# A change to a kernel

A Trainium2 kernel in raw Bass. Each change is traced through the code before it is run; then its result is given, and at the end why.

## The inputs

From the reference program:

~~~python
D_MODEL = 1024
BATCH = 1
SEQ = 256
DEPTH = 2
GRID_W = 64
CTX_LEN = 256
D_FF = 2816
MIX_W = D_MODEL
A_W = MIX_W // 2
B_W = MIX_W - A_W
GMLP_GROUPS = 4
GMLP_CH = A_W // GMLP_GROUPS
GMLP_CHUNK = 128
HGRN_HEADS = 4
HGRN_K = B_W // HGRN_HEADS
HGRN_V = B_W // HGRN_HEADS
HGRN_CHUNK = 64
IN_W = 2 * A_W + 5 * B_W
N_MOD = 9
EPS = 1e-6
POS_THETA = 10000.0
_first_inputs = first_inputs
_narrow_inputs = first_inputs
HEAD_DIM = 128
BLOCK = 128
NEG_INF = -1e30
RET_HEADS = D_MODEL // 256
RET_DK = 128
RET_DV = 256
RET_CHUNK = 128
RET_THETA = 10000.0
SWA_HEADS = D_MODEL // HEAD_DIM
SWA_KV_HEADS = 2
WINDOW = 128
T5_BUCKETS = 32
T5_MAX_DIST = 128
AX_HEADS = D_MODEL // HEAD_DIM
AX_KV_HEADS = 2
AX_THETA = 10000.0
D_FF_2 = 4 * D_MODEL
N_EVEN = (DEPTH + 1) // 2
N_ODD = DEPTH // 2
RET_Q = RET_HEADS * RET_DK
RET_V = RET_HEADS * RET_DV
SWA_Q = SWA_HEADS * HEAD_DIM
SWA_KV = SWA_KV_HEADS * HEAD_DIM
EVEN_IN = 2 * RET_Q + 2 * RET_V + SWA_Q + 2 * SWA_KV
def setup_inputs(seed=0):
    out = dict(first_inputs(seed))
    for name, value in second_inputs(seed + 1).items():
        if name != "x":
            out[name + "_2"] = value
    return out
def setup_inputs(seed=0):
    import zlib
    import numpy as np
    out = dict(_drawn_inputs(seed))
    spreads = {}
    factors = {'norm_mix_2': 3.181,
     'ret_norm_2': 8.0,
     'swa_q_norm_2': 8.0,
     'swa_k_norm_2': 8.0,
     'swa_sink_2': 8.0,
     't5_table_2': 4.087,
     'ax_q_norm_2': 8.0,
     'ax_k_norm_2': 8.0,
     'norm_mlp_2': 3.478}
    for name, (base, spread) in spreads.items():
        noise = np.random.default_rng([zlib.crc32(name.encode()), seed]).standard_normal(out[name].shape)
        drawn = base * np.exp(spread * noise) if base else spread * noise
        out[name] = __import__('jax').numpy.asarray(drawn.astype(out[name].dtype))
    for name, factor in factors.items():
        out[name] = (out[name] * factor).astype(out[name].dtype)
    return out
~~~

## The kernel

This version passes the check below. Parts that the changes do not touch are left out, as marked.

~~~python
from contextlib import ExitStack
import numpy as np
import concourse.bass as bass
from concourse import mybir
from concourse.alu_op_type import AluOpType as ALU
F32 = mybir.dt.float32
F32R = mybir.dt.float32r
U8 = mybir.dt.uint8
ACT = mybir.ActivationFunctionType
AXX = mybir.AxisListType.X
P = 128
D = 1024
KB = D // P
# ... lines 14 to 22 left out
ADA_START = 16
# ... lines 24 to 36 left out
    PRM[_name] = _at
    _at += _n
PRM_N = _at
def plan_slots():
    plan, slot, unit, ada = [], 0, 0, ADA_START
    def phase(kind, slots, units, rate=0, **more):
        nonlocal slot, unit, ada
        plan.append(dict(kind=kind, slot=slot, slots=slots, unit=unit, units=units, ada=ada, rate=rate, **more))
        slot += slots
        unit += units
        ada += min(rate * slots, ADA_UNITS - ada)
    norm = 0
    def do_norm(**more):
        nonlocal norm
# ... lines 51 to 56 stand in the diff
            do_norm(gain=("g_ffn1", "g_ffn2")[which], layer=l, mods=(0 + 6 * which, 1 + 6 * which), tokens=tokens,
                    first=(l == 0 and which == 0))
        for t, nb in enumerate(THIRDS):
            if l + which == 2 and t:
# ... lines 61 to 74 stand in the diff
        do_norm(gain="g_mix", layer=l, mods=(3, 4), tokens=both, first=False)
        phase("w_in", 14, 14, 1, tokens=lat, layer=l)
        plan.append(dict(kind="mixer", layer=l, unit=unit))
        plan.append(dict(kind="gate", layer=l, mod=5, half=False, ada=ada))
        phase("down", 4, 4, tokens=lat, kin=8, gate=5, layer=l, per=1, first=True)
        ffn(l, 1, 1 if l == 0 else 0, lat)
    assert ada == ADA_UNITS, ada
    def do_late_norm(gain, l, final=False):
        plan.append(dict(kind="late_norm", gain=gain, layer=l, final=final))
    for l in range(2):
        do_late_norm("g_mix2", l, final=(l == 0))
        phase("in_even" if l == 0 else "in_odd", 18 if l == 0 else 6, 18 if l == 0 else 6, tokens=256, layer=l)
        phase("down", 8 if l == 0 else 4, 4, tokens=256, kin=8, gate=None, layer=l, per=2 if l == 0 else 1, first=True,
              by_half=(l == 0), by_pair=(l == 1))
        do_late_norm("g_mlp2", l)
        for h in range(2):
            phase("mlp_up", 8, 8, tokens=256, layer=l)
            phase("down", 8, 4, tokens=256, kin=8, gate=None, layer=l, per=2, first=(h == 0))
    for this, after in zip(plan, plan[1:] + [dict(kind=None)]):
        this["squares"] = this["kind"] == "down" and after["kind"] == "norm"
        this["feeds"] = after if this["kind"] == "down" and after["kind"] == "late_norm" else None
        after["fed_by"] = this
    for this in plan:
        if this["kind"] == "norm":
            this["by_stream"] = this["tokens"] == 512 and not this["first"]
    for this, after in zip(plan, plan[1:] + [dict(kind=None)]):
        this["ends_by_stream"] = after.get("by_stream", False)
        after["begins_by_stream"] = this.get("by_stream", False)
    held = None
    for this in plan:
        if this.get("rate"):
            this["turns"], held = held, (None if this["kind"] == "w_in" or this["ends_by_stream"] else this)
    for before, this in zip(plan, plan[1:]):
        this["late"] = before if before["kind"] == "late_norm" else None
    return plan, slot
PLAN, SLOTS = plan_slots()
END_UNIT = PLAN[-1]["unit"] + PLAN[-1]["units"]
# ... lines 112 to 166 left out
class Tally:
    def __init__(self, eng):
        self.eng, self.n, self.squares = eng, {}, 0
    def at(self, sem):
        return self.n.get(id(sem), 0)
    def skip(self, sem, by=1):
        self.n[id(sem)] = self.at(sem) + by
    def take(self, sem, by=1):
        self.skip(sem, by)
        self.eng.wait_ge(sem, self.at(sem))
def build(nc, T):
    ctx = ExitStack()
    with ctx:
        base = [nc.sbuf_base + (-nc.sbuf_base) % 64]
        def place(name, shape, dt=F32, at=None):
            size = int(np.prod(shape[1:])) * (1 if dt == U8 else 4)
            if at is None:
# ... lines 184 to 194 left out
        X = place("X", [P, KB, 512])
        aH, aG, aZ, aT = room(32768), room(32768), room(57344), room(8192)
        HH = place("HH", [P, KB, 512], F32R, aH)
        HL = place("HL", [P, KB, 512], F32R, aH + 16384)
# ... lines 199 to 208 left out
        RSTD = place("RSTD", [P, 512])
        S2 = place("S2", [P, 2, 512], F32, aT)
        T2 = place("T2", [P, 2, 512], F32, aT + 4096)
# ... lines 212 to 221 left out
        MODS = place("MODS", [P, 9, KB, 2])
# ... lines 223 to 231 left out
        SM = place("SM", [P, 5, 16])
        QS = place("QS", [P, 16])
# ... lines 234 to 246 left out
        V, I = Ztm[:, 0], Ztm[:, 3]
# ... lines 248 to 308 left out
        t_ready, hh_ready, h_ready = sem("t_ready"), sem("hh_ready"), sem("h_ready")
# ... lines 310 to 340 left out
        def repeat(eng, n, body, loop=True, first=0):
            if loop and n > first + 1:
                with eng.Fori(first, n) as i:
                    body(i)
            else:
                for i in range(first, n):
                    body(i)
# ... lines 348 to 388 left out
        def _(sp):
# ... lines 390 to 398 left out
            sp.dma_start(X[:, :, 0:NL], T["x"].rearrange("(k p) t -> p k t", p=P)).then_inc(x_landed, 16)
            sp.dma_start(X[:, :, NL:2 * NL], T["ctx"].rearrange("(k p) t -> p k t", p=P)).then_inc(ctx_landed, 16)
# ... lines 401 to 436 left out
            for ph in PLAN:
# ... lines 438 to 441 left out
                if "slots" in ph:
                    def body(it, ph=ph, first=False):
                        for j in range(2):
                            slot = it * 2 + (ph["slot"] + j)
                            if behind_mixer(ph) and it == 1 and j == 0:
                                sp.wait_ge(osum_ready, 4 if ph["layer"] == 0 else 6)
# ... lines 448 to 451 left out
                            if ph["kind"] == "w_in" and ph["layer"] == 1 and it == 1 and j == 0:
                                bounds(ph)
                            if behind_mixer(ph) and ph["layer"] == 1 and it == 1 and j == 1:
# ... lines 455 to 457 left out
                    if ph["slot"] == 0:
                        body(0, first=True)
                    repeat(sp, ph["slots"] // 2, body, loop=ph["kind"] != "w_in" and not behind_mixer(ph), first=int(ph["slot"] == 0))
                if ph["kind"] == "gate" and ph["layer"] == 0 and ph["mod"] == 8:
# ... lines 462 to 465 left out
            sp.dma_start(T["out"].rearrange("(k p) t -> p k t", p=P), X[:, :, 0:NL]).then_inc(out_done, 16)
            sp.wait_ge(out_done, 16)
        @block.tensor
        def _(pe):
# ... lines 470 to 499 left out
            def ada_behind(ph, it, j):
                if j == 0 and has_ada(ph, it):
# ... lines 502 to 504 left out
                    if it == 0 and ph["turns"]:
                        ada_finish(ph["turns"], int(PLAN[PLAN.index(ph) - 1]["kind"] == "gate"))
                if j == 1 and ph["kind"] == "w_in" and it == ada_its(ph) - 1:
                    ada_finish(ph)
            def fm_slot(slot, par, j, N, src_hi, src_lo, nk=KB, start=True, stop=True, each=None, k0=0):
                for kb in range(k0, nk):
                    slot_half(slot, kb)
                    if each is not None:
# ... lines 513 to 518 left out
            def tm_slot(slot, par, j, blocks, rows, each=None):
                per, (h_hi, h_lo) = blocks // 2, rows
                for r in range(per):
                    for kb in range(KB):
                        if r == 0:
                            slot_half(slot, kb)
                            if each is not None:
                                each(kb)
                        for m in range(2):
                            tb = per * m + r
# ... lines 529 to 537 left out
            def norm(ph):
                N = ph["tokens"]
# ... lines 540 to 544 left out
                if ph.get("mods"):
                    n.skip(mods_read, 4 if ph["first"] else 1)
            def unit_sums(ph, u):
                for kb in (2 * u, 2 * u + 1):
                    column_sums(bank(4)[:, 0:ph["tokens"]], kb == 0, bool(ph["feeds"]) and kb == KB - 1, ph["tokens"])
                    if ph["feeds"] and ph["feeds"]["final"]:
                        column_sums(bank(6)[:, 0:ph["tokens"]], kb == 0, kb == KB - 1, ph["tokens"])
# ... lines 552 to 564 left out
            def units_by_stream(ph):
                kin = ph["kin"]
                def part(u, s, ms=(0, 1)):
                    j, t = u % 2, streams(512)[s][1]
                    for m in ms:
                        w = slice(P * m, P * m + P)
                        for kb in range(kin):
                            if s == 1 and m == 0:
                                slot_half(ph["slot"] + u, kb)
                            mm = three(bank(2 * (1 - s) + j)[:, NL * m:NL * m + NL], WH[:, j, kb, w], WL[:, j, kb, w],
                                       GH[:, kb, t], GL[:, kb, t], kb == 0, kb == kin - 1)
# ... lines 576 to 578 left out
                if ph["rate"]:
# ... lines 580 to 582 left out
                if ph["rate"]:
                    ada_finish(ph)
                pe.wait_ge(bank_read[1], 2 + ph["unit"] + BANK_CREDIT)
                part(2, 0, (0,))
                part_sums(3, 1)
                part(2, 0, (1,)).then_inc(mm_done, 1)
                part(3, 0).then_inc(mm_done, 1)
                part_sums(2, 0)
            def factor_columns():
                pe.wait_ge(r_ready, n.at(r_ready) + 1)
                n.skip(r_ready)
                for tb in range(2):
                    mm = pe.matmul(bank(5)[:, 2 * tb:2 * tb + 2], RSTD[0:1, P * tb:P * tb + P], ones[0:1, 0:2],
                                   start=True, stop=True)
                mm.then_inc(rcol_mm, 1)
            def weights_phase(ph, normed, before):
# ... lines 599 to 604 stand in the diff
                g_step = 2 if before in ("even", "odd") else 1
                gbase = n.at(gl_ready) - g_blocks // g_step
                def g_block(kb):
                    if kb % g_step == 0:
                        pe.wait_ge(gl_ready, gbase + kb // g_step + 1)
                def body(it, begins=False, first=False):
                    for j in range(2):
                        slot = it * 2 + (ph["slot"] + j)
                        pe.wait_ge(bank_read[j], it * 2 + (ph["unit"] + BANK_CREDIT))
                        each = h_block if normed and j == 0 else None
                        if ph["slot"] == 0 and j == 0 and first:
                            def each(kb):
                                inside_first_slot(kb)
# ... lines 618 to 628 left out
                        elif kind == "down":
                            g_hi, g_lo = (G2H, G2L) if ph["gate"] is None else (GH, GL)
                            mm = fm_slot(slot, j, j, N, lambda kb: g_hi[:, kb, 0:N], lambda kb: g_lo[:, kb, 0:N],
                                         nk=ph["kin"], each=g_block if j == 0 else None,
                                         k0=4 if behind_mixer(ph) and not 2 * it + j > 1 else 0)
# ... lines 634 to 640 left out
                        if begins and j == 0:
                            if ph["late"]["fed_by"].get("by_pair"):
# ... lines 643 to 648 left out
                        if ph["rate"]:
# ... lines 650 to 656 left out
                def pair_by_stream():
                    def block(j, s, kb):
# ... lines 659 to 661 left out
                        if j == 0:
                            pe.wait_ge(h_ready, hbase + KB * (1 - s) + kb + 1)
                        for m in range(2):
                            if kind == "w_in":
                                tok = slice(P * (2 * s + m), P * (2 * s + m) + P)
                                mm = three(bank(2 * j + m)[:, t], HH[:, kb, tok], HL[:, kb, tok], WH[:, j, kb, :], WL[:, j, kb, :],
                                           kb == 0, kb == KB - 1)
                            else:
                                w = slice(P * m, P * m + P)
                                mm = three(bank(2 * j + m)[:, t], WH[:, j, kb, w], WL[:, j, kb, w], HH[:, kb, t], HL[:, kb, t],
# ... lines 672 to 685 left out
                    for j in range(2):
# ... lines 687 to 689 left out
                        if ph["rate"]:
# ... lines 691 to 757 left out
                if ph.get("by_half"):
# ... lines 759 to 788 left out
            def spatial_gate(ph, i):
                if i not in (10, 12):
                    return
                if i == 10:
                    pe.wait_ge(ws_landed, 32 * (ph["layer"] + 1))
                    n.take(dve_to_pe)
                for g in ((0, 1, 2) if i == 10 else (3,)):
                    if g == 3:
                        pe.wait_ge(gate_read, ph["layer"] + 1)
# ... lines 798 to 801 left out
            def mixer(ph):
# ... lines 803 to 901 left out
                down = PLAN[PLAN.index(ph) + 2]
# ... lines 903 to 1037 left out
            def pair_turn(blocks):
                pe.matmul(bank(7), rot_ax, Z2[:, blocks, :], start=True, stop=True).then_inc(turned_ready, 1)
# ... lines 1040 to 1083 left out
            def inside_slot(ph, i):
                first = PLAN.index(ph) if ph["kind"] == "in_odd" else PLAN.index(ph) - 1
                def evicted(k):
                    pe.wait_ge(bank_read[k % 2], PLAN[first]["unit"] + 2 * (k // 2) + 2 + BANK_CREDIT)
# ... lines 1088 to 1187 left out
        def _(act):
# ... lines 1189 to 1203 left out
            def square(dst_n, src, scale=1.0):
                if n.squares >= 2:
                    act.wait_ge(sq_used, n.squares - 1)
                act.activation(S2[:, n.squares % 2, 0:dst_n], src, ACT.Square, scale=scale).then_inc(sq_ready, 1)
# ... lines 1208 to 1220 left out
            def norm_by_stream(ph):
                down = ph["fed_by"]
                def squares(u, s):
                    t = streams(512)[s][1]
                    act.wait_ge(bank_read[1 - s], down["unit"] + BANK_CREDIT + 2 + u - 1)
# ... lines 1226 to 1236 left out
                def high(s, kbs):
                    t = streams(512)[s][1]
                    for kb in kbs:
                        n.take(t_ready)
                        act.activation(HH[:, kb, t], T2[:, kb % 2, t], ACT.Identity,
                                       bias=MODS[:, ph["mods"][0], kb, s:s + 1]).then_inc(hh_ready, 1)
# ... lines 1243 to 1254 left out
            def first_root(s):
                t = streams(512)[s][1]
                n.take(var_ready)
                act.activation(RSTD[:, t], RSTD[:, t], ACT.Sqrt).then_inc(std_ready, 1)
# ... lines 1259 to 1263 left out
            def norm(ph):
                N = ph["tokens"]
                if ph["by_stream"]:
                    return norm_by_stream(ph)
                if ph["first"]:
                    act.activation(RSTD[:, 0:1], PR[:, PRM["sel"]:PRM["sel"] + 1], ACT.Sqrt)
                    quarters = S2[:].rearrange("p a (b t) -> p (a b) t", b=2)
                    for s, t in streams(N):
                        if s:
                            act.wait_ge(ctx_landed, 16)
                        for kb in range(KB):
# ... lines 1275 to 1278 left out
                            act.activation(quarters[:, kb % 4, :], X[:, kb, t], ACT.Square).then_inc(sq_ready, 1)
# ... lines 1280 to 1286 left out
                else:
                    n.take(var_ready)
                    act.activation(RSTD[:, 0:N], RSTD[:, 0:N], ACT.Sqrt).then_inc(std_ready, 1)
                for kb in range(KB):
                    n.take(t_ready)
                    for s, t in streams(N):
                        ins = act.activation(HH[:, kb, t], T2[:, kb % 2, t], ACT.Identity,
                                             bias=MODS[:, ph["mods"][0], kb, s:s + 1])
                    ins.then_inc(hh_ready, 1)
# ... lines 1296 to 1302 left out
            def shifted_up(ph):
                u0, before = ph["unit"] + BANK_CREDIT, n.at(shifted_t)
                def body(it, begins=False):
# ... lines 1306 to 1308 left out
                    for m in range(2):
                        act.wait_ge(bank_read[0], it * 2 + (u0 + m + 1))
                        act.activation(S2[:, m, 0:NL], T2[:, m, NL:2 * NL], ACT.Silu, bias=SHIFTED[:, m:m + 1])\
                            .then_inc(shifted_s, 1)
                    after_slot(ph, it, 1, 2)
                    for m in range(2):
                        act.wait_ge(shifted_t, it * 2 + (before + m + 1))
                        act.activation(blk(GH, it * 2 + m, slice(0, NL)), T2[:, m, 0:NL], ACT.Copy).then_inc(gh_ready, 1)
                if ph["late"]:
                    body(0, True)
                repeat(act, ph["slots"] // 2, body, first=int(bool(ph["late"])))
                n.skip(shifted_t, ph["slots"])
            def ffn_up(ph):
                if ph["shifted"]:
                    return shifted_up(ph)
                N = ph["tokens"]
                u0 = ph["unit"] + BANK_CREDIT
                def body(it):
# ... lines 1327 to 1331 left out
                    for m in range(2):
                        act.wait_ge(bank_read[1], it * 2 + (u0 + m + 1))
                        act.activation(blk(GH, it * 2 + m, slice(0, N)), T2[:, m, 0:N], ACT.Copy).then_inc(gh_ready, 1)
                repeat(act, ph["slots"] // 2, body)
            def late_root(ph):
                n.take(var_ready)
                r = RSTD[:, 0:2 * NL if ph["final"] else NL]
                act.activation(r, r, ACT.Sqrt).then_inc(std_ready, 1)
            def mlp_up(ph):
                before = n.at(dve_to_act)
                def body(it, begins=False):
# ... lines 1343 to 1351 left out
                if ph["late"]:
                    body(0, True)
                repeat(act, ph["slots"] // 2, body, first=int(bool(ph["late"])))
                n.skip(dve_to_act, 2 * ph["slots"])
            def feeding_down(ph):
                N, per, late = ph["tokens"], ph["per"], ph["feeds"]
                if ph.get("by_pair"):
# ... lines 1359 to 1361 left out
                    for u in range(4):
                        for kb in (2 * u, 2 * u + 1):
                            act.wait_ge(bank_read[u // 2], ph["unit"] + BANK_CREDIT + 2 * (u % 2) + kb % 2 + 1)
                            act.activation(H2H[:, kb, :], X[:, kb, 0:N], ACT.Copy, scale=late_gain(late, kb)).then_inc(hh_ready, 1)
                        if u == 3:
                            after_slot(ph, 0, 3, 4)
                        for kb in (2 * u, 2 * u + 1):
                            square(N, X[:, kb, 0:N])
                    return
                if ph.get("by_half"):
# ... lines 1372 to 1377 left out
                for u in range(4):
                    it, v = u // 2, u % 2
                    for s in range(per * v, per * v + per - 1):
                        if not ph.get("by_half"):
                            after_slot(ph, it, s, 2 * per)
                    for m in range(2):
                        kb = 2 * u + m
                        act.wait_ge(bank_read[v], 2 * it + ph["unit"] + BANK_CREDIT + m + 1)
                        if kb == 0 and late.get("mods"):
                            act.activation(HH[:, :, N:N + 2], MODS[:, late["mods"][0]], ACT.Copy).then_inc(hh_ready, 1)
                        act.activation(fed_rows(late)[0][:, kb, 0:N], X[:, kb, 0:N], ACT.Copy, scale=late_gain(late, kb))\
                            .then_inc(hh_ready, 1)
                    if ph.get("by_half"):
                        after_slot(ph, 0, 4 + u, 8)
                    else:
                        after_slot(ph, it, per * v + per - 1, 2 * per)
                    for m in range(2):
                        kb = 2 * u + m
                        g = PRM["g_final"] + kb
                        if u < 3:
                            ins = added_square(X[:, kb, 0:N], slice(0, N))
                            if late["final"]:
                                ins = added_square(X[:, kb, 0:N], slice(N, 2 * N), scale=PR[:, g:g + 1])
                            add_square(ins)
                        else:
                            if m == 0:
                                act.wait_ge(acc_used, n.at(acc_ready))
                            square(N, X[:, kb, 0:N])
                            if late["final"]:
                                square(N, X[:, kb, 0:N], scale=PR[:, g:g + 1])
            def down(ph):
                if ph["feeds"]:
                    return feeding_down(ph)
                N, sq0 = ph["tokens"], n.squares
# ... lines 1412 to 1417 stand in the diff
                            for m in range(2):
                                if ph["ends_by_stream"]:
                                    add_square(added_square(X[:, 2 * v + m, 0:N], slice(0, N)))
                                    continue
                                act.wait_ge(sq_used, it * 4 + (sq0 + 2 * v + m - 1))
                                act.activation(S2[:, (sq0 + m) % 2, 0:N], blk(X, it * 4 + (2 * v + m), slice(0, N)), ACT.Square)\
# ... lines 1424 to 1430 stand in the diff
                N, l = ph["tokens"], ph["layer"]
                if l == 0:
                    act.wait_ge(bias_stored, 16)
                    act.wait_ge(bounds_stored, 16)
                for i in range(14):
                    if i < 13:
                        after_slot(ph, i // 2, i % 2, 2)
                    else:
                        act.wait_ge(mm_done, ph["slot"] + 14)
                    j, which = i % 2, i // 2
                    for m in range(2):
                        b = bank(2 * j + m)
                        if which < 4:
                            per = token_major(ph, i) // 2
                            blocks = slice(m, 4, 2) if i < 2 else slice(per * m, per * m + per)
                            out = Ztm[:, (which + 1) % 4, blocks, 256 * j:256 * j + 256]
                            ins = act.activation(out, b[:, 0:256 * per].rearrange("p (a f) -> p a f", a=per),
                                                 ACT.Gelu_apprx_tanh if which == 3 else ACT.Copy)
                        else:
                            dst, f = {4: (U, ACT.Gelu_apprx_tanh), 5: (Q, ACT.Silu), 6: (OG, ACT.Silu)}[which]
# ... lines 1451 to 1453 left out
            def in_proj(ph):
                for i in range(ph["slots"]):
# ... lines 1456 to 1459 left out
                    if token_major(ph, i):
                        act.wait_ge(rcol_ready, ph["layer"] + 1)
                        for m in range(2):
                            act.activation(Z2[:, 2 * i + m, :], bank(2 * j + m)[:, 0:NL], ACT.Copy, scale=RCOL[:, m:m + 1])\
# ... lines 1464 to 1468 left out
            def behind_pair_slot(ph, i):
# ... lines 1470 to 1479 left out
                def exps(p):
                    n.take(dve_to_act)
                    for i in range(4 * p, 4 * p + 4):
                        h, b = i // 2, i % 2
                        ins = act.activation(SBO[:, h, b, :], bank(4 + h % 2)[:, NL * b:NL * b + NL], ACT.Exp,
                                             scale=QS[:, i:i + 1], bias=SM[:, 1, i:i + 1], accum_out=SM[:, 3, i:i + 1])
# ... lines 1486 to 1523 left out
            def behind_slot(ph, i):
# ... lines 1525 to 1536 left out
                def exps(heads):
                    for i in range(2 * heads[0], 2 * heads[-1] + 2):
                        ins = act.activation(SB_[:, i // 2, i % 2, :], SB_[:, i // 2, i % 2, :], ACT.Exp, bias=SM[:, 1, i:i + 1],
# ... lines 1540 to 1600 left out
            def prepare(ph, i):
                l, N = ph["layer"], ph["tokens"]
                if i in (1, 4):
# ... lines 1604 to 1608 left out
                    act.activation(LF[d][:], LF[d][:], ACT.Ln, bias=1.0).then_inc(act_to_dve, 1)
# ... lines 1610 to 1613 left out
                if i in (3, 7) and l == 1:
# ... lines 1615 to 1617 left out
                    act.activation(T8[:], T8[:], ACT.Ln, bias=1.0).then_inc(act_to_dve, 1)
# ... lines 1619 to 1622 left out
                if i in (11, 12):
                    for g in ((0, 1) if i == 11 else (2, 3)):
                        n.take(dve_to_act)
                        act.activation(GH[:, g, 0:N], T2[:, g % 2, 0:N], ACT.Copy).then_inc(gh_ready, 1)
# ... lines 1627 to 1630 left out
            def mixer(ph):
# ... lines 1632 to 1684 left out
                for h in range(4):
                    n.take(dve_to_act)
                    act.activation(GH[:, 4 + h, 0:N], T2[:, h % 2, 0:N], ACT.Copy).then_inc(gh_ready, 1)
            def decays(ph):
                part = ph["part"]
                if part == 1:
# ... lines 1691 to 1693 left out
                    act.activation(LG[:, 1, :], LG[:, 1, :], ACT.Ln, bias=1.0).then_inc(act_to_dve, 1)
# ... lines 1695 to 1734 left out
        def _(dve):
# ... lines 1736 to 1759 left out
            def gate(ph):
# ... lines 1761 to 1771 left out
            def modulations(ph):
                l, mods = ph["layer"], ph["mods"]
# ... lines 1774 to 1781 left out
            def norm(ph):
                N, l = ph["tokens"], ph.get("layer", 0)
                mods = ph.get("mods")
# ... lines 1785 to 1798 left out
                if ph["first"]:
                    for s, t in streams(N):
                        n.take(sq_used, KB)
                        dve.tensor_scalar(RSTD[:, t], bank(4 - s)[:, 0:NL], 1.0 / D, EPS, ALU.mult, ALU.add).then_inc(var_ready, 1)
# ... lines 1803 to 1810 left out
                if hbase:
                    dve.wait_ge(h_ready, hbase)
                def scaled(kb):
                    if kb >= 2:
                        dve.wait_ge(h_ready, hbase + kb - 1)
                    for s, t in streams(N):
                        a = MODS[:, mods[1], kb, s:s + 1]
                        ins = dve.scalar_tensor_tensor(T2[:, kb % 2, t], X[:, kb, t], a, (bank(4) if ph["first"] else RSTD)[:, t],
                                                       ALU.mult, ALU.mult)
                    ins.then_inc(t_ready, 1)
                def lower(kb):
# ... lines 1822 to 1825 left out
                    ins.then_inc(h_ready, 1)
# ... lines 1827 to 1842 left out
            def norm_by_stream(ph):
                down, shift, scale = ph["fed_by"], ph["mods"][0], ph["mods"][1]
# ... lines 1845 to 1849 left out
                        ins = dve.scalar_tensor_tensor(X[:, kb, t], b[:, NL * m:NL * m + NL], MODS[:, down["gate"], kb, s:s + 1],
                                                       X[:, kb, t], ALU.mult, ALU.add)
# ... lines 1852 to 1860 left out
                def scaled(s, kb):
                    t = streams(512)[s][1]
                    if kb >= 2:
                        dve.wait_ge(h_ready, hbase + KB * (1 - s) + kb - 1)
                    dve.scalar_tensor_tensor(T2[:, kb % 2, t], X[:, kb, t], MODS[:, scale, kb, s:s + 1], bank(6)[:, t],
                                             ALU.mult, ALU.mult).then_inc(t_ready, 1)
                def lower(s, kb):
                    t = streams(512)[s][1]
                    n.take(hh_ready)
                    dve.scalar_tensor_tensor(HL[:, kb, t], T2[:, kb % 2, t], MODS[:, shift, kb, s:s + 1],
                                             HH[:, kb, t].bitcast(F32), ALU.add, ALU.subtract).then_inc(h_ready, 1)
# ... lines 1872 to 1883 left out
                dve.wait_ge(h_ready, hbase)
                inverse(1)
                scaled(1, 0)
                dve.wait_ge(mm_done, down["slot"] + 3)
                evict(2, 0)
                after_slot(down, 1, 0, 2)
                for kb in range(KB):
# ... lines 1891 to 1895 left out
                    if kb == 4:
                        dve.wait_ge(mm_done, down["slot"] + 4)
# ... lines 1898 to 1906 left out
            def setup(ph):
# ... lines 1908 to 1912 left out
                dve.tensor_tensor(p1, lb[:, :, 1], kept, ALU.subtract).then_inc(dve_to_act, 1)
# ... lines 1914 to 1935 left out
            def ffn_up(ph):
# ... lines 1937 to 1940 left out
                def body(it):
# ... lines 1942 to 1949 left out
                    for m in range(2):
                        dve.wait_ge(gh_ready, it * 2 + (g0 + m + 1))
                        rest(blk(GL, it * 2 + m, slice(0, N)), T2[:, m, 0:N], blk(GH, it * 2 + m, slice(0, N)))\
                            .then_inc(gl_ready, 1)
                repeat(dve, ph["slots"] // 2, body)
                if ph["rate"]:
# ... lines 1956 to 1958 left out
            def shifted_up(ph):
# ... lines 1960 to 1963 left out
                def body(it, begins=False):
# ... lines 1965 to 1969 left out
                    for m in range(2):
                        dve.tensor_tensor(T2[:, m, NL:2 * NL], bank(m)[:, 0:NL], RSTD[:, 0:NL], ALU.mult)\
# ... lines 1972 to 1976 left out
                    for m in range(2):
                        dve.tensor_tensor(T2[:, m, 0:NL], bank(2 + m)[:, 0:NL], RSTD[:, 0:NL], ALU.mult).then_inc(bank_read[1], 1)
                    for m in range(2):
                        t = T2[:, m, 0:NL]
# ... lines 1981 to 1984 left out
                    for m in range(2):
                        dve.wait_ge(gh_ready, it * 2 + (g0 + m + 1))
                        rest(blk(GL, it * 2 + m, slice(0, NL)), T2[:, m, 0:NL], blk(GH, it * 2 + m, slice(0, NL))).then_inc(gl_ready, 1)
                if late:
                    body(0, True)
                repeat(dve, ph["slots"] // 2, body, first=int(bool(late)))
# ... lines 1991 to 2003 left out
            def late_mean(ph):
                sums = 2 if adds_squares(ph["fed_by"]) else KB
                n.take(sq_used, 2 * sums if ph["final"] else sums)
                r = RSTD[:, 0:NL]
                if ph["final"]:
                    r1 = RSTD[:, NL:2 * NL]
# ... lines 2010 to 2014 left out
            def late_inverse(ph):
                n.take(std_ready)
                r = RSTD[:, 0:NL]
                dve.reciprocal(r, r).then_inc(r_ready, 1)
                n.take(r_ready)
            def mlp_up(ph):
# ... lines 2021 to 2024 left out
                def body(it, begins=False):
                    for j in range(2):
# ... lines 2027 to 2031 left out
                        for m in range(2):
                            dve.wait_ge(gh_ready, it * 4 + (g0 + 2 * j + m - 3))
                            dve.wait_ge(gl_ready, it * 4 + (l0 + 2 * j + m - 3))
                            dve.scalar_tensor_tensor(S2[:, m, c], bank(2 * j + m)[:, 0:NL], 0.0, RSTD[:, 0:NL],
                                                     ALU.max, ALU.mult).then_inc(bank_read[j], 1)
                        for m in range(2):
                            dve.wait_ge(bank_read[j], it * 2 + (u0 + m + 1))
                            dve.tensor_tensor(T2[:, m, c], S2[:, m, c], S2[:, m, c], ALU.mult).then_inc(dve_to_act, 1)
                        for m in range(2):
                            b = it * 4 + (2 * j + m)
                            dve.wait_ge(gh_ready, it * 4 + (g0 + 2 * j + m + 1))
                            rest(blk(G2L, b, slice(0, NL)), T2[:, m, c], blk(G2H, b, slice(0, NL))).then_inc(gl_ready, 1)
                if late:
                    body(0, True)
                repeat(dve, ph["slots"] // 2, body, first=int(bool(late)))
                n.skip(gh_ready, 2 * ph["slots"])
                n.skip(gl_ready, 2 * ph["slots"])
            def feeding_down(ph):
                N, per, late = ph["tokens"], ph["per"], ph["feeds"]
                if ph.get("by_pair"):
# ... lines 2052 to 2057 left out
                    for u in range(4):
# ... lines 2059 to 2062 left out
                        for m in range(2):
                            x = X[:, 2 * u + m, 0:N]
                            dve.tensor_tensor(x, bank(u)[:, NL * m:NL * m + NL], x, ALU.add).then_inc(bank_read[u // 2], 1)
                        for kb in (2 * u, 2 * u + 1):
                            n.take(hh_ready)
                            dve.scalar_tensor_tensor(H2L[:, kb, :], X[:, kb, 0:N], late_gain(late, kb), H2H[:, kb, :].bitcast(F32),
                                                     ALU.mult, ALU.subtract).then_inc(h_ready, 1)
                    after_slot(ph, 0, 3, 4)
                    n.skip(h_ready, KB)
                    return
                if ph.get("by_half"):
# ... lines 2074 to 2076 left out
                if late.get("mods"):
                    modulations(late)
                for u in range(4):
                    it, v = u // 2, u % 2
                    for s in range(per * v, per * v + per - 1):
                        if not ph.get("by_half"):
                            after_slot(ph, it, s, 2 * per)
                    if u:
                        add_unit(u == 1, slice(0, 2 * N if late["final"] else N))
                    dve.wait_ge(mm_done, ph["slot"] + (5 + u if ph.get("by_half") else per * (u + 1)))
                    b0 = unit_bank(u) if ph.get("by_half") else 2 * v
                    for m in range(2):
                        kb = 2 * u + m
                        x, b = X[:, kb, 0:N], bank(b0 + m)[:, 0:N]
                        if ph["gate"] is None:
                            ins = dve.tensor_tensor(x, b, x, ALU.add)
                        else:
                            ins = dve.scalar_tensor_tensor(x, b, MODS[:, ph["gate"], kb, 0:1], x, ALU.mult, ALU.add)
                        ins.then_inc(bank_read[v], 1)
                    for m in range(2):
                        kb = 2 * u + m
                        high, low = fed_rows(late)
                        if kb == 0 and late.get("mods"):
                            n.take(hh_ready)
                            rest(low[:, :, N:N + 2], MODS[:, late["mods"][0]], high[:, :, N:N + 2])
                        n.take(hh_ready)
                        dve.scalar_tensor_tensor(low[:, kb, 0:N], X[:, kb, 0:N], late_gain(late, kb), high[:, kb, 0:N].bitcast(F32),
                                                 ALU.mult, ALU.subtract).then_inc(h_ready, 1)
                    if ph.get("by_half"):
                        after_slot(ph, 0, 4 + u, 8)
# ... lines 2107 to 2112 stand in the diff
                N, per = ph["tokens"], ph["per"]
                def body(it):
                    for v in range(2):
                        for s in range(per):
# ... lines 2117 to 2122 stand in the diff
                                x = blk(X, it * 4 + (2 * v + m), t)
                                if ph["gate"] is None:
                                    ins = dve.tensor_tensor(x, bank(2 * v + m)[:, t], x, ALU.add)
                                else:
                                    a = MODS[:, ph["gate"], bass.ds(it * 4 + (2 * v + m), 1), s:s + 1]\
                                        .rearrange("p a s -> p (a s)")
                                    ins = dve.scalar_tensor_tensor(x, bank(2 * v + m)[:, t], a, x, ALU.mult, ALU.add)
# ... lines 2130 to 2136 stand in the diff
                for i in range(ph["slots"]):
                    if i < 13:
                        after_slot(ph, i // 2, i % 2, 2)
                    if i == 2 * ada_its(ph) - 2:
                        rows_copy(ph)
                    prepare(ph, i)
            def in_proj(ph):
                late = ph["late"]
                if ph["kind"] == "in_odd":
                    n.skip(score_read, 2)
                    angles()
                late_mean(late)
                for i in range(ph["slots"]):
# ... lines 2150 to 2153 left out
                    if not token_major(ph, i):
                        dve.wait_ge(mm_done, ph["slot"] + i + 1)
                        for m in range(2):
                            dve.tensor_tensor(Z2[:, 2 * i + m, :], bank(2 * j + m)[:, 0:NL], RSTD[:, 0:NL], ALU.mult)\
# ... lines 2158 to 2160 left out
                    if i == 2:
                        dve.wait_ge(rcol_mm, ph["layer"] + 1)
                        dve.tensor_copy(RCOL[:], bank(5)[:, 0:4:2]).then_inc(rcol_ready, 1)
                    if late["final"] and i == 1:
                        r1 = RSTD[:, NL:2 * NL]
                        link(dve.reciprocal(r1, r1))
                    if late["final"] and 3 <= i < 7:
                        for kb in (2 * i - 6, 2 * i - 5):
                            g = PRM["g_final"] + kb
                            dve.scalar_tensor_tensor(X[:, kb, 0:NL], X[:, kb, 0:NL], PR[:, g:g + 1], RSTD[:, NL:2 * NL],
# ... lines 2171 to 2182 left out
            def behind_pair_slot(i):
                def rope(blocks, k):
                    z = Z2[:, blocks, :]
# ... lines 2186 to 2263 left out
            def behind_slot(i):
# ... lines 2265 to 2273 left out
                def maxima(half):
# ... lines 2275 to 2279 left out
                    dve.tensor_tensor(SM[:, 2, c], sink[:, c], SM[:, 0, c], ALU.subtract)
# ... lines 2281 to 2391 left out
            def prepare(ph, i):
                l, N = ph["layer"], ph["tokens"]
                tbs = N // P
                if i in (1, 4):
# ... lines 2396 to 2398 left out
                    dve.tensor_tensor(KK[:, d], LF[d][:], KK[:, d], ALU.subtract).then_inc(dve_to_act, 1)
# ... lines 2400 to 2449 left out
            def mixer(ph):
# ... lines 2451 to 2562 left out
                def lower(h):
                    n.take(gh_ready)
                    rest(GL[:, 4 + h, 0:N], T2[:, h % 2, 0:N], GH[:, 4 + h, 0:N]).then_inc(gl_ready, 1)
# ... lines 2566 to 2597 left out
    def slots(w, cols, k0=0, k1=None):
# ... lines 2599 to 2608 left out
        for nb in THIRDS:
# ... lines 2610 to 2675 left out
~~~

## The check

Each version is built for the chip and then run in the instruction-level simulator with its race detector on. The run must end, and the outputs must be finite and agree with the reference within bounds. A version can fail by a data race, a semaphore race, a deadlock, NaN or inf, wrong values, a read of memory that it has not written, or a refusal by the build. The simulator fills memory that was never written with NaN and refuses most reads of bytes that still belong to an earlier tile.

## Change 1, to the kernel above

~~~diff
--- before.py
+++ after.py
@@ -51,6 +51,7 @@
         plan.append(dict(kind="norm", index=norm, slot=slot, unit=unit, ada=ada, **more))
         norm += 1
     def ffn(l, which, rate, tokens):
+        at = len(plan)
         if l + which == 2:
             plan.append(dict(kind="late_norm", gain="g_ffn2", layer=l, final=False, mods=(6, 7), ada=ada))
         else:
@@ -61,14 +62,16 @@
                 plan.append(dict(kind="decays", part=2 * t - 1))
             if l + which == 0 and t:
                 plan.append(dict(kind=("", "setup_loads", "setup")[t]))
-            phase("ffn_up", nb, nb, rate, tokens=tokens, blocks=nb, layer=l, third=t, shifted=(l + which == 2))
+            phase("ffn_up", nb, nb, rate, tokens=tokens, blocks=nb, layer=l, third=t, shifted=(l + which == 2 and t == 0),
+                  renewed=(l + which == 2 and t == 1))
             if l + which == 0 and t == 2:
                 plan.append(dict(kind="bounds"))
             if t == 0:
                 plan.append(dict(kind="gate", layer=l, mod=2 + 6 * which, half=True, ada=ada))
             if l + which == 2:
                 plan.append(dict(kind="decays", part=2 * t))
-            phase("down", 4, 4, rate, tokens=tokens, kin=nb, gate=2 + 6 * which, layer=l, per=1, first=(t == 0))
+            phase("down", 4, 4, rate, tokens=tokens, kin=nb, gate=2 + 6 * which, layer=l, per=1, first=(t == 0),
+                  renews=plan[at] if l + which == 2 and t == 0 else None)
     for l in range(2):
         both, lat = 512, (512 if l == 0 else 256)
         ffn(l, 0, 1, both)
@@ -599,6 +602,8 @@
                 kind, N = ph["kind"], ph["tokens"] + (2 if ph.get("shifted") else 0)
                 hbase = n.at(h_ready)
                 loop = kind not in ("w_in", "in_even", "in_odd")
+                if ph.get("renewed"):
+                    n.take(h_ready, KB)
                 def h_block(kb):
                     pe.wait_ge(h_ready, hbase + kb + 1)
                 g_blocks = ph.get("kin", 0) * ph.get("per", 1)
@@ -1412,6 +1417,12 @@
                 def body(it):
                     for s in range(2 * ph["per"]):
                         after_slot(ph, it, s, 2 * ph["per"])
+                        if ph.get("renews"):
+                            for m in range(2):
+                                n.take(t_ready)
+                                kb = 4 * it + 2 * s + m
+                                act.activation(HH[:, kb, 0:N], T2[:, m, 0:N], ACT.Identity,
+                                               bias=MODS[:, ph["renews"]["mods"][0], kb, 0:1]).then_inc(hh_ready, 1)
                         if ph["squares"] and s % ph["per"] == ph["per"] - 1:
                             v = s // ph["per"]
                             act.wait_ge(bank_read[v], it * 2 + (ph["unit"] + 2 + BANK_CREDIT))
@@ -1424,7 +1435,7 @@
                                     .then_inc(sq_ready, 1)
                 if ph["ends_by_stream"]:
                     return body(0)
-                repeat(act, 2, body, ph is not PLAN[-1])
+                repeat(act, 2, body, ph is not PLAN[-1] and not ph.get("renews"))
                 if ph["squares"]:
                     n.squares += KB
             def w_in(ph):
@@ -2107,6 +2118,17 @@
                     else:
                         after_slot(ph, it, per * v + per - 1, 2 * per)
                 n.skip(h_ready, KB)
+            def renewed_rows(late, k0, N):
+                shift, scale = late["mods"]
+                for m in range(2):
+                    if k0:
+                        dve.wait_ge(h_ready, n.at(h_ready) + k0 + m - 1)
+                    dve.scalar_tensor_tensor(T2[:, m, 0:N], X[:, k0 + m, 0:N], MODS[:, scale, k0 + m, 0:1], RSTD[:, 0:N],
+                                             ALU.mult, ALU.mult).then_inc(t_ready, 1)
+                for m in range(2):
+                    n.take(hh_ready)
+                    dve.scalar_tensor_tensor(HL[:, k0 + m, 0:N], T2[:, m, 0:N], MODS[:, shift, k0 + m, 0:1],
+                                             HH[:, k0 + m, 0:N].bitcast(F32), ALU.add, ALU.subtract).then_inc(h_ready, 1)
             def down(ph):
                 if ph["feeds"]:
                     return feeding_down(ph)
@@ -2117,6 +2139,8 @@
                             after_slot(ph, it, per * v + s, 2 * per)
                         if v and ph["ends_by_stream"]:
                             add_unit(True, slice(0, N))
+                        if ph.get("renews"):
+                            renewed_rows(ph["renews"], 4 * it + 2 * v, N)
                         dve.wait_ge(mm_done, it * (2 * per) + (ph["slot"] + per * v + per))
                         for m in range(2):
                             for s, t in streams(N):
@@ -2130,7 +2154,9 @@
                             ins.then_inc(bank_read[v], 1)
                 if ph["ends_by_stream"]:
                     return body(0)
-                repeat(dve, 2, body, ph is not PLAN[-1])
+                repeat(dve, 2, body, ph is not PLAN[-1] and not ph.get("renews"))
+                if ph.get("renews"):
+                    n.skip(h_ready, KB)
                 if ph["rate"]:
                     rows_copy(ph)
             def w_in(ph):
~~~

### Trace

1. The hunks, in order.
   - Plan, `ffn`: `at = len(plan)` marks the entry appended next. `shifted` now holds only for `t == 0` of the last ffn, and `renewed` marks `t == 1`. The down of `t == 0` carries `renews=plan[at]`.
   - PE `weights_phase`: `n.take(h_ready, KB)` when renewed.
   - ACT `down`: eight Identity activations, `T2` to `HH`, taking `t_ready` and incrementing `hh_ready`. The loop is unrolled.
   - DVE `renewed_rows`: reads `X`, `MODS`, `RSTD` and `HH`, writes `T2` and `HL`, increments `t_ready` and `h_ready`.
   - DVE `down`: calls it before the `mm_done` wait, is unrolled, and skips `h_ready` by KB.

2. Plan. With l + which == 2, the first append after `at` is the late_norm dict with `mods=(6, 7)`. `plan[at]` is therefore that dict, because the append precedes the down. For other calls the conditional does not index at all. Slots, units and ada are unchanged. `tokens` is 256, so the new rows are N = 256, in stream 0.

3. Arithmetic. The old thirds held X times a gain in `HH`, multiplied the product by `RSTD`, and added `SHIFTED`. The renewed form is T2 = X * MODS[7] * RSTD, then + MODS[6]. This is the expression of `norm`, where `scaled` uses `mods[1]` and the bias uses `mods[0]`. `modulations(late)` runs in `feeding_down` for this late norm, so column 7 has its gain form. Does the gate disturb it? The gate handles mod 8, not 6 or 7. Is `RSTD` already the reciprocal? `shifted_up` multiplies banks by `RSTD[:, 0:NL]`, so it is.

4. Is X still the value before the first down? By trips: it 0, v 0 renews kb 0,1 and then evicts 0,1; it 0, v 1 handles 2,3; it 1, v 0 handles 4,5; it 1, v 1 handles 6,7. Each read of `X[:, k0 + m]` precedes its update. The update is also ordered after the reader's completion: `n.take(hh_ready)` needs ACT, and ACT took `t_ready` from that read. `RSTD` belongs to the old X, so the rows are consistent.

5. ACT against DVE indices. ACT has per = 1, s = 0,1, `kb = 4 * it + 2 * s + m`, `T2[:, m]`. DVE uses `T2[:, m]` with k0 = 4it + 2v. The same sequence 0..7 arises, with t_ready +8 against 8 takes and hh_ready +8 against 8 takes. For one pair, DVE issues both T2 writes, then takes hh_ready twice. ACT takes t_ready twice and does not wait on `h_ready`, so no cycle forms.

6. T2 reuse inside the phase. Block kb overwrites the slot read by the low part of kb-2. The wait is base + k0 + m - 1: for kb 2 it is base+1, for kb 3 base+2, for kb 7 base+6. Each says that lower(kb-2) finished. The DVE tally stays at base until `n.skip(h_ready, KB)` after the loop, so the base is right throughout. ACT's reader of kb-2 is covered by its hh_ready take.

7. First T2 write, kb 0 and 1. Earlier readers of `T2[:, m, 0:NL]` are ACT's Copy to `GH` and DVE's `rest` to `GL` in the last `shifted_up` trip. The ACT read is closed by `dve.wait_ge(gh_ready, it * 2 + (g0 + m + 1))`. The DVE read is on the same engine, with no printed `gl_ready` wait before k0 = 0. Could the new write overtake that read? The gate and decays part 0 of DVE lie between, though their lines are not printed. The Trainium skill documents stale same-engine read-after-write. It describes VectorE's queue as strict FIFO, with the next operation held until the pipe drains, but warns that an instruction that is not held starts earlier. This is write-after-read with whole phases between, so no failure follows, but it remains a residual doubt.

8. `HH` and `HL` overwritten while PE still reads them for third 0? The first t_ready comes after DVE consumed banks 2 and 3 of the last ffn_up slot, which requires that slot's matmuls to be finished. The wait itself lies in the omitted lines of `shifted_up`, but its bank read must have it. Down 0 on PE reads `GH`/`GL`, not `HH`. ACT's write of `HH` is behind t_ready, so it inherits this order. The extra columns N:N+2 are left alone and the later thirds do not use them: `N` is now 256 there.

9. PE side. The renewed phase is t = 1, preceded by decays, not by a norm. `hbase` is read before the take, yet it serves `h_block`, which is used when `normed`, and `pair_by_stream`, which this phase does not run. The take waits for base + 8 before any matmul of third 1, and each h_ready increment follows an HL write that itself followed the HH write. The phase t = 2 inherits this. Later `hbase` values on PE are 8 higher, matching DVE's skip. The take sits outside the hardware loop.

10. Deadlock? DVE reaches the last `renewed_rows` after waiting mm_done for down slot 3 of 4. PE's down slots need `gl_ready` and `bank_read`, both already produced or produced by the evictions. PE waits for h_ready only after issuing all of down 0. ACT's new activations need `t_ready` there, behind `after_slot`. All the waits move forward.

11. Plain `ffn_up` at N = 256. `bank_read` waits use `ph["unit"] + BANK_CREDIT` in both forms, two increments per bank pair and trip. `shifted_t` is skipped by `ph["slots"]` only inside `shifted_up`, so its tally shrinks with its increments. `N` is taken from tokens, and `late` is None for t = 1 and 2, so the missing `begins` path does not matter. The interior lines are omitted, but the same function served the 512-token ffns.

12. Could decays use `T2` as scratch from part 0 to part 1, across the down? The placements of its temporaries and its DVE lines are left out. The visible part 1 works in `LG`. `T2` was already overwritten by every `shifted_up`, so only data carried across the down alone would be lost; no printed line shows such a use.

13. Operands. `scalar_tensor_tensor` with SBUF inputs and a [P,1] scalar, and Identity with a [P,1] bias into F32R `HH`, match the forms in `norm`. All inputs start at partition 0, so the two-input quadrant hazard is absent. No PSUM is touched, and no tile is new.

14. Weighing. No printed line gives a certain fault. The riskiest new access is the overwrite of `T2` and `HH` at the start of down 0. It is closed by the `gh_ready` waits of `shifted_up` and by `n.take(t_ready)`; the rows reach PE through `n.take(h_ready, KB)`. What remains is the same-engine T2 reuse and the unseen decays scratch. The forecast is that the version passes.

Verdict before the run: it passes the check (chance of passing: 79 in 100).

### Result

The version passed the check. It also gave the right result on a Trainium2 chip.

## Why change 1 passed

A near version failed with a data race:

~~~text
RaceCondition: Single-core race (core 0)
WRITE(T2_62) without proper synchronization with prior op READ(T2_62) which is DVE instruction #1194, but this WRITE is only synchronized with DVE instructions through #1193.
[cut]
~~~

From that version to this one:

~~~diff
--- before.py
+++ after.py
@@ -2122,4 +2122,6 @@
                 shift, scale = late["mods"]
                 for m in range(2):
+                    if k0:
+                        dve.wait_ge(h_ready, n.at(h_ready) + k0 + m - 1)
                     dve.scalar_tensor_tensor(T2[:, m, 0:N], X[:, k0 + m, 0:N], MODS[:, scale, k0 + m, 0:1], RSTD[:, 0:N],
                                              ALU.mult, ALU.mult).then_inc(t_ready, 1)
~~~

The new down reuses two T2 slots for eight blocks, so blocks 2 to 7 each overwrite a slot that an earlier lower pass on the same engine read. The line that keeps this right is `dve.wait_ge(h_ready, n.at(h_ready) + k0 + m - 1)`. For k0 = 2 it waits for base+1 and base+2; for k0 = 6, base+5 and base+6: always the increment of block kb-2's lower pass. The base stays fixed because no printed line of the loop takes or skips `h_ready`, and `n.skip(h_ready, KB)` comes after it.

The near version lacks exactly this wait. There `n.take(hh_ready)` proves that ACT's reads of T2 finished and, since ACT took their `t_ready`, that the T2 writes finished. It proves nothing about the lower pass that reads T2 afterwards. The message names a T2 write ordered only through DVE #1193 against the T2 read #1194. Likely #1193 is the second T2 write of a pair, #1194 the first lower pass, and the racing write block 2's.

The deciding rule comes from the message: the detector does not accept DVE program order for a write after a read. The Trainium skill's VectorE page measures stale data for a same-engine read after write; it gives no such measurement for this order. The near version on a chip: not run.

The trace in hindsight. Step 6 decided it: it matched each wait to the lower pass of kb-2, and base+1, base+2 and base+6 recount correctly. Step 7 left open the first T2 write against the last `rest` read in `shifted_up`, with no printed `gl_ready` wait. Its reason that no failure follows, a write after a read with phases between, does not hold under this check: the near version's message reports a DVE write after a DVE read as a race, so such a pair needs a wait or an explicit drain; step 14's `gh_ready` waits cover ACT's read there, not this one. The pass shows the detector found that reuse ordered, though the ordering line is not printed. Step 8 inferred an omitted `mm_done` wait, step 11 rested on omitted interior lines, and step 12 on the omitted decays; the pass bears all three out for this run.

To carry over. When a loop on VectorE starts reusing a small scratch ring, match every rewrite to a wait or an explicit drain that covers the last reader of that slot, same-engine readers included, and, where the wait counts from a fixed base as here, check that the base stays fixed across the trips.
